# A change to a kernel

A Trainium2 kernel in raw Bass. Each change is traced through the code before it is run; then its result is given, and at the end why.

## The inputs

From the reference program:

~~~python
D_MODEL = 1024
BATCH = 1
SEQ = 256
DEPTH = 2
GRID_W = 64
CTX_LEN = 256
CONV_WIDTH = 3
D_CONV = 512
N_DIFF_HEADS = 4
DIFF_QK_DIM = 64
DIFF_V_DIM = 128
D_ATTN = N_DIFF_HEADS * DIFF_V_DIM
N_FOURIER_GROUPS = 8
FOURIER_GROUP = D_MODEL // N_FOURIER_GROUPS
D_FF = 4 * D_MODEL
Q_BLOCK = 128
ROPE_BASE = 10000.0
LN_EPS = 1e-6
SUBLN_EPS = 1e-5
DEEPNORM_ALPHA = (2.0 * DEPTH) ** 0.25
DEEPNORM_BETA = (8.0 * DEPTH) ** -0.25
N_EVEN = (DEPTH + 1) // 2
N_ODD = DEPTH // 2
COL_CONV = 3 * D_CONV
COL_Q = N_DIFF_HEADS * 2 * DIFF_QK_DIM
COL_K = N_DIFF_HEADS * 2 * DIFF_QK_DIM
COL_V = D_ATTN
Q0 = COL_CONV
K0 = Q0 + COL_Q
V0 = K0 + COL_K
D_IN = V0 + COL_V
N_MIXERS = 2
N_LAYERS_A = (DEPTH + 1) // 2
N_LAYERS_B = DEPTH // 2
FOX_HEADS = 16
FOX_HEAD_DIM = D_MODEL // FOX_HEADS
FOX_IN = 4 * D_MODEL + FOX_HEADS
RET_HEADS = 4
RET_QK_DIM = D_MODEL // RET_HEADS
RET_V_DIM = 2 * D_MODEL // RET_HEADS
RET_CHUNK = 128
N_GROUPS = 4
EXPERTS_PER_GROUP = 8
TOP_K = 2
EPS = 1e-6
def setup_inputs(seed=0):
    out = dict(first_inputs(seed))
    for name, value in second_inputs(seed + 1).items():
        if name != "x":
            out[name + "_2"] = value
    return out
def setup_inputs(seed=0):
    import zlib
    import numpy as np
    out = dict(_drawn_inputs(seed))
    spreads = {}
    factors = {'ada_b': 3.352,
     'lambda_qk': 6.393,
     'subln_g': 8.0,
     'ret_gn_gain_2': 5.215,
     'norm_mix_2': 3.089,
     'router_group_b_2': 5.549,
     'router_expert_b_2': 7.617,
     'norm_final_2': 2.88}
    for name, (base, spread) in spreads.items():
        noise = np.random.default_rng([zlib.crc32(name.encode()), seed]).standard_normal(out[name].shape)
        drawn = base * np.exp(spread * noise) if base else spread * noise
        out[name] = __import__('jax').numpy.asarray(drawn.astype(out[name].dtype))
    for name, factor in factors.items():
        out[name] = (out[name] * factor).astype(out[name].dtype)
    return out
~~~

## The kernel

This version passes the check below. Parts that the changes do not touch are left out, as marked.

~~~python
import math
from contextlib import ExitStack
import numpy as np
import concourse.bass as bass
from concourse import mybir
P = 128
D = 1024
KT = D // P
SEQ = 256
TT = SEQ // P
GRID_W = 64
DEPTH = 2
# ... lines 13 to 35 left out
RING = 4
BANKS = 8
SH1, SC1, G1, SH2, SC2, G2 = (KT * i for i in range(6))
CONSTS = {}
# ... lines 40 to 43 left out
    CONSTS[_name] = (_at, _n)
    _at += _n
N_CONST = _at
# ... lines 47 to 50 left out
VEC2 = {"ln_g": 0, "ln_b": 32, "mix": 64, "ffn": 80, "final": 96, "subln": 104, "conv": 105}
N_VEC2 = 117
ROW_ROUTER = 256
N_ROW = 256 + DEPTH * (GROUPS + E)
NR = GROUPS + E
# ... lines 56 to 78 left out
TILES = {}
_at = 0
for _name, _n in ([("vecs", 2), ("x", 4), ("ada_0", 2), ("z", 4), ("ada_fold_0", 2), ("ada_1", 2),
                   ("ada_fold_1", 2), ("w_in", 8), ("zc", 4), ("w_in_1", 8), ("rope_q", 2),
                   ("w_kv", 8), ("rope_k", 2), ("attn", len(ATTN)), ("mix", 8), ("post1_0", 2), ("mod2_0", 2), ("w1_0", 33), ("w2_0", 8),
                   ("post2_0", 2), ("fold_a", 2), ("mod1_1", 2), ("fold_b", 2), ("dft_in", 8), ("dft_out", 8), ("fourier", 8), ("post1_1", 2), ("fold_c", 1),
                   ("mod2_1", 2), ("w1_1", 33), ("w2_1", 8), ("post2_1", 2),
                   ("fox_norm", 1), ("forget", 1), ("fox_q", 8), ("fox_k", 8), ("fox_v", 4), ("fox_attn", len(FOX)), ("fox_out", 8),
# ... lines 87 to 93 stand in the diff
    f32, f32r, i32, u32 = mybir.dt.float32, mybir.dt.float32r, mybir.dt.int32, mybir.dt.uint32
    ALU, ACT, AX = mybir.AluOpType, mybir.ActivationFunctionType, mybir.AxisListType
    ds = bass.ds
    with ExitStack() as ctx:
        start_of = {}
        def sb(name, shape, dt=f32):
            start_of[name] = -(-nc.sbuf_base // 32) * 32
            return ctx.enter_context(nc.sbuf_tensor(name, shape, dt))[tuple(slice(None) for _ in shape)]
        sems = {}
        def S(name):
            if name not in sems:
                sems[name] = ctx.enter_context(nc.semaphore(name))
            return sems[name]
        dense_w = sb("dense_w", [P, RING, 2, D])
# ... lines 108 to 111 left out
        const = sb("const", [P, N_CONST])
        vec = sb("vec", [P, P + N_VEC2])
        mod = sb("mod", [P, DEPTH, 6 * KT, 2])
# ... lines 115 to 118 left out
        router_w = sb("router_w", [P, DEPTH, KT, NR])
        forget_w = sb("forget_w", [P, KT, FOX_HEADS])
        forget_b = sb("forget_b", [FOX_HEADS, 1])
        small = sb("small", [P, 136])
# ... lines 123 to 127 left out
        def part(t, at, *shape):
            n = int(np.prod(shape))
            v = t[:, at:at + n]
            if len(shape) == 2:
                return v.rearrange("p (a b) -> p a b", a=shape[0])
            if len(shape) == 3:
                return v.rearrange("p (a b c) -> p a b c", a=shape[0], b=shape[1])
            return v
        pieces = ew.rearrange("p (j a r n) -> p j a r n", j=PIECES // 2, a=2, r=2)
        wk = work[:, :]
# ... lines 138 to 175 left out
        w_low = parts("w_low", "dense_w", 0, [RING, 2, D])
# ... lines 177 to 195 left out
        fexp = [part(wk, 6144, 2, 384), part(wk, 9728, 2, 384)]
        fpT = part(wk, 6912, 2, 384)
# ... lines 198 to 203 stand in the diff
        xg_more = part(wk, 3072, KT, P)
        sil = part(wk, 4096, 512)
        hid = part(wk, 4608, 512)
        hidT = part(wk, 5120, 4, P)
        y_high = parts("y_high", "work", 5632, [D])
        y_low = parts("y_low", "work", 9728, [D])
# ... lines 210 to 213 left out
        pickT = parts("pickT", "work", 7680, [TT * P])
        slot_w = small[:, 92:93]
# ... lines 216 to 218 left out
        out_tok = part(wk, 8704, TT, D)
# ... lines 220 to 245 left out
        ffn_gain = sb("ffn_gain", [P, DEPTH * KT])
# ... lines 247 to 251 left out
        tile_ready = S("tile_ready")
# ... lines 253 to 256 left out
        rows_used = S("rows_used")
        def vcol(at):
            return vec[:, at:at + 1]
# ... lines 260 to 266 stand in the diff
                sc, sh = (SC1, SH1) if name[3] == "1" else (SC2, SH2)
                return lambda k: mcol(l, sc + k), lambda k: mcol(l, sh + k)
            at = 16 * l + 8 * (name[4] == "2")
            return lambda k: vcol(P + VEC2["ln_g"] + at + k), lambda k: vcol(P + VEC2["ln_b"] + at + k)
        def out_of(name, n):
            return S("normed"), KT * ALL_NORMS.index(name) + n
        PAIRED = ["mod2_0", "mod2_1", "fox_norm", "ret_norm"]
        def paired(part, name, n):
            return S(f"pair_{part}"), KT * PAIRED.index(name) + n
        def bank(t):
            return ps[t % BANKS]
        def wait_tile(eng, t):
            eng.wait_ge(tile_ready, t + 1)
        def wait_evac(eng, t):
            eng.wait_ge(evacuated[t % BANKS], t // BANKS + 1)
        def open_bank(pe, t, i=0):
            if t >= BANKS:
                pe.wait_ge(evacuated[t % BANKS], t // BANKS + i)
        def evac(ins, t):
            return ins.then_inc(evacuated[t % BANKS], 1)
        WEIGHTS = [("ada", [A["ada_w"][0][:, r * D:(r + 1) * D] for r in range(ADA_PE)], ["ada_0", "ada_1"])]
        WEIGHTS += [("w_in", [A["w_in"][0][:, i * D:(i + 1) * D] for i in range(3)], ["w_in", "w_in_1", "w_kv"]),
                    ("mix", [A["w_out_mix"][0]], ["mix"])]
        for l in range(DEPTH):
            WEIGHTS += [(f"w1_{l}", [A["mlp_w1"][l][:, i * D:(i + 1) * D] for i in range(4)], [(f"w1_{l}", 8 * i + i // 2) for i in range(4)]),
                        (f"w2_{l}", [A["mlp_w2"][l][i * D:(i + 1) * D, :] for i in range(4)], [None, None, None, f"w2_{l}"])]
# ... lines 293 to 316 left out
        for at, (name, i, j) in enumerate(CHUNKS):
# ... lines 318 to 332 left out
        def wait_used(sp, at):
            if LAST_TILE[at] is None:
                sp.wait_ge(rows_used, USED[at])
            else:
                wait_tile(sp, LAST_TILE[at])
        def wait_chunk(eng, at):
            eng.wait_ge(dense_in[at % RING], 16 * (at // RING + 1))
        def split_high(act, at, scale=1.0):
# ... lines 341 to 343 left out
            nc.scalar.activation(HIGH_OF[at], dense_w[:, at % RING], ACT.Copy, scale=scale).then_inc(S("w_high_ready"), 1)
        def split_low(dve, at, scale=None):
            dve.wait_ge(S("w_high_ready"), SPLIT_NO[at])
            high = HIGH_OF[at].bitcast(f32)
            if scale is None:
                ins = nc.vector.tensor_tensor(w_low[:, at % RING], dense_w[:, at % RING], high, ALU.subtract)
            else:
                ins = nc.vector.scalar_tensor_tensor(w_low[:, at % RING], dense_w[:, at % RING], scale, high, ALU.mult, ALU.subtract)
# ... lines 352 to 354 left out
        def load_ada(queue, q):
# ... lines 356 to 358 left out
            queue.dma_start(ada_w[q % HALVES], A["ada_w"][r // 6][k * P:(k + 1) * P, (r % 6) * D:(r % 6 + 1) * D]).then_inc(
# ... lines 360 to 364 left out
        def _(sp):
            def load(at):
                if at >= RING:
                    wait_used(sp, at - RING)
                sp.dma_start(dense_w[:, at % RING], SOURCE[at].rearrange("(k p) n -> p k n", p=P)).then_inc(dense_in[at % RING], 16)
            def load_experts(l, pair, j, swap=None):
                for a in range(2):
                    e = ds(2 * pair + a if swap is None else 2 * pair + swap if a == 0 else 2 * pair + 1 - swap, 1)
                    if j < KT // 2:
                        src = A["expert_w_gu_2"][l, e, j * 2 * P:(j + 1) * 2 * P, :]
                    else:
                        src = A["expert_w_down_2"][l, e, (j - KT // 2) * 2 * P:(j - KT // 2 + 1) * 2 * P, :]
                    sp.dma_start(pieces[:, j, a].rearrange("p r n -> p (r n)"), src.rearrange("e (p r) n -> p (e r n)", r=2)).then_inc(
                        expert_in[2 * j + a], 16)
            sp.dma_start(const[:, 0:N_FIRST], A["consts"][:, 0:N_FIRST]).then_inc(S("in_const"), 16)
            sp.dma_start(x_tok, A["x"][0].rearrange("(t p) d -> p t d", p=P)).then_inc(S("in_x"), 16)
            for at in range(chunk("w_in", 1, 0)):
                load(at)
            sp.dma_start(ctx_tok, A["ctx"][0].rearrange("(t p) d -> p t d", p=P)).then_inc(S("in_ctx"), 16)
            sp.dma_start(const[:, N_FIRST:], A["consts"][:, N_FIRST:]).then_inc(S("in_const_rest"), 16)
# ... lines 385 to 388 left out
            wait_tile(sp, TILES["fold_a"] + 1)
            sp.dma_start(dft, A["dft"]).then_inc(S("in_dft"), 16)
            for at in range(chunk("w1_1", 0, 0), chunk("ret_in", 0, 0)):
                load(at)
            wait_tile(sp, TILES["fox_attn"] + fox_tile(KT - 1, 5))
            for j in range(3):
                load_experts(0, 0, j)
            for l in range(DEPTH):
                wait_tile(sp, TILES["ret_out" if l else "fox_out"] + 7)
                for j in range(3 if l == 0 else 4, PIECES // 2):
                    load_experts(l, 0, j)
# ... lines 400 to 405 stand in the diff
                    for j in range(PIECES // 2):
                        sp.wait_ge(expert_used, PIECES * (PAIRS * l + i - 1) + 2 * j + 2)
                        load_experts(l, i, j, swap)
                if l == 0:
                    for q in range(4):
                        wait_evac(sp, TILES["combine_0"] + q)
                    sp.dma_start(decay, A["decay"].rearrange("p (a b) -> p a b", a=RET_HEADS)).then_inc(S("in_decay"), 16)
# ... lines 413 to 416 left out
                    wait_tile(sp, TILES["ret_g1"] + 7)
# ... lines 418 to 420 left out
            for t in range(TT):
                sp.wait_ge(S("out_act"), t + 1)
                sp.wait_ge(S("out_dve"), t + 1)
                sp.dma_start(out[0, t * P:(t + 1) * P, :], out_tok[:, t]).then_inc(S("out_stored"), 16)
            sp.wait_ge(S("out_stored"), 16 * TT)
        @block.tensor
        def _(pe):
            mm = nc.tensor.matmul
            ident = K("ident")
            def by_rows(name, i, tile, tiles, piece, ready=None, opens=True, closes=True):
                for j in range(RING):
# ... lines 432 to 435 left out
                    for n in range(tiles):
# ... lines 437 to 441 left out
                        if closes and j == RING - 1:
                            last.then_inc(tile_ready, 1)
# ... lines 444 to 467 left out
            def stat(t, weights, src, tiles, ready):
# ... lines 469 to 472 left out
                last.then_inc(tile_ready, 1)
            def squares_ready(name):
                def ready(k):
                    if k % 2 == 0:
                        pe.wait_ge(S("squares"), 4 * ALL_NORMS.index(name) + k // 2 + 1)
# ... lines 478 to 487 left out
            def rms_norm(name):
                stat(TILES[name], K("mean_d"), squares, KT, squares_ready(name))
                keep_warm(TILES[name] + 1, WARM)
# ... lines 491 to 494 left out
            nc.tensor.transpose(bank(t)[:, P:P + N_VEC2], vrow2[0:N_VEC2, :], ident[0:N_VEC2, 0:N_VEC2]).then_inc(tile_ready, 1)
            mm(bank(t + 1)[:, 0:N_ROW], K("ones")[0:1, :], rows_in[0:1, :], start=True, stop=True).then_inc(tile_ready, 1)
            def turn(name, src):
                for q in range(4):
# ... lines 499 to 504 left out
                    last.then_inc(tile_ready, 1)
            def fold_ada(t, *rotations):
                for x, r in enumerate(rotations):
# ... lines 508 to 511 left out
                    last.then_inc(tile_ready, 1)
            pe.wait_ge(S("in_x"), 16)
            turn("x", x_tok)
            def ada(r, then=None):
                for c in range(RING):
                    at = chunk("ada", r, c)
                    wait_chunk(pe, at)
                    for q in range(2):
# ... lines 520 to 526 left out
                        if c == RING - 1:
                            last.then_inc(tile_ready, 1)
# ... lines 529 to 532 left out
                for q in range(2):
# ... lines 534 to 539 left out
                    last.then_inc(tile_ready, 1)
# ... lines 541 to 563 left out
            def swapped(name, raw):
                for b in range(2):
# ... lines 566 to 569 left out
                    last.then_inc(tile_ready, 1)
# ... lines 571 to 582 left out
            for step in range(N_DIFF + 2):
                if step < N_DIFF:
                    pe.wait_ge(S("rope_q_out"), step // 2 + 1)
                    pe.wait_ge(S("rope_k_out"), step // 2 + 1)
                    for qt in range(TT):
                        for c in range(2):
                            t = T0 + diff_tile(step, 2 * qt + c)
                            open_bank(pe, t)
                            mm(bank(t)[:, :], qrot[c][:, step, qt * P:(qt + 1) * P], kall[:, step, :],
                               start=True, stop=True).then_inc(tile_ready, 1)
                if 1 <= step <= N_DIFF:
                    g = step - 1
                    for qt in range(TT):
# ... lines 596 to 600 left out
                        last.then_inc(tile_ready, 1)
# ... lines 602 to 608 left out
                    last.then_inc(tile_ready, 1)
                if step >= 2:
# ... lines 611 to 614 left out
                    mm(bank(t)[:, 0:SEQ], K("mean_v"), sq_o[g % 2], start=True, stop=True).then_inc(tile_ready, 1)
# ... lines 616 to 621 left out
            def mlp(l):
                layer_norm(f"post1_{l}", resid, lambda k: wait_evac(pe, TILES["mix" if l == 0 else "fourier"] + k),
                           fold_last if l else None)
                layer_norm(f"mod2_{l}", h, lambda k: pe.wait_ge(*out_of(f"post1_{l}", k + 1)))
# ... lines 626 to 636 left out
            layer_norm("mod1_1", h, lambda k: pe.wait_ge(*out_of("post2_0", k + 1)), lambda: fold_ada(TILES["fold_b"], 8, 9))
            pe.wait_ge(S("in_dft"), 16)
            for g in range(KT):
                t = TILES["dft_in"] + g
                pe.wait_ge(*out_of("mod1_1", g + 1))
# ... lines 642 to 645 left out
                last.then_inc(tile_ready, 1)
            for g in range(KT):
# ... lines 648 to 655 left out
                last.then_inc(tile_ready, 1)
# ... lines 657 to 666 left out
            for k in range(KT):
                pe.wait_ge(*out_of("fox_norm", k + 1))
                last = mm(bank(t)[0:FOX_HEADS, 0:SEQ], forget_w[:, k, :], u[:, k, :], start=k == 0, stop=k == KT - 1)
            last.then_inc(tile_ready, 1)
# ... lines 671 to 681 left out
            def gate_tile(n):
# ... lines 683 to 690 left out
                last.then_inc(tile_ready, 1)
            for step in range(FOX_HEADS // 2 + 1):
                if step < FOX_HEADS // 2:
                    for a in range(2):
# ... lines 695 to 700 left out
                        last.then_inc(tile_ready, 1)
                for n in FOX_GATES_AT.get(step, ()):
                    gate_tile(n)
                if step >= 1:
                    g = step - 1
                    for a in range(2):
# ... lines 707 to 711 left out
                        last.then_inc(tile_ready, 1)
# ... lines 713 to 723 left out
                    last.then_inc(tile_ready, 1)
            by_rows("fox_out", 0, TILES["fox_out"], 8, columns(fgate_high, fgate_low), lambda j: pe.wait_ge(S("fgate_low"), 2 * j + 2))
            def experts(l):
                out = TILES["ret_out" if l else "fox_out"]
                for q in range(4):
                    t = TILES[f"hn_{l}"] + q
                    tt, half = q % 2, q // 2
                    open_bank(pe, t)
                    for n in range(4):
# ... lines 733 to 735 left out
                        last = nc.tensor.transpose(apart, h[:, k, tt * P:(tt + 1) * P], ident)
                    last.then_inc(tile_ready, 1)
                t = TILES[f"router_{l}"]
                open_bank(pe, t)
# ... lines 740 to 742 left out
                        last = mm(bank(t)[:, tt * NR:(tt + 1) * NR], h[:, k, tt * P:(tt + 1) * P], router_w[:, l, k, :],
                                  start=k == 0 and tt == 0, stop=k == KT - 1 and tt == TT - 1)
# ... lines 745 to 753 stand in the diff
                open_bank(pe, t)
                pe.wait_ge(S("choices"), l + 1)
# ... lines 756 to 759 left out
                mm(bank(t)[:, 2 * E:3 * E], K("ones"), pick_e[:, 2, 1, :], start=False, stop=True).then_inc(tile_ready, 1)
# ... lines 761 to 773 left out
                def gather(half, source):
                    for k in range(4 * half, 4 * half + 4):
                        for tt in range(TT):
                            for x in (hn_high, hn_low):
                                last = mm(free[2 + half][:, (k % 4) * P:(k % 4 + 1) * P], x[:, tt, k * P:(k + 1) * P], source[:, tt, :],
                                          start=tt == 0 and x is hn_high, stop=tt == TT - 1 and x is hn_low)
# ... lines 780 to 782 left out
                def project(rows, loaded, used=None, first=SLOTS):
                    for k in range(KT):
# ... lines 785 to 789 left out
                        if used is not None:
                            last.then_inc(used, 1)
                    return last
                def down(loaded, used=None, first=SLOTS):
                    for f in range(4):
# ... lines 795 to 799 left out
                        if used is not None:
                            last.then_inc(used, 1)
                    return last
                def turn_pick(source, done):
                    for tt in range(TT):
                        last = nc.tensor.transpose(free[1][:, tt * P:(tt + 1) * P], source[:, tt, :], ident)
                    last.then_inc(done, 1)
                def turn_hidden(done):
# ... lines 808 to 814 stand in the diff
                                      start=False, stop=False)
                    return last
                def pending(count):
# ... lines 818 to 824 left out
                with pe.Fori(0, PAIRS) as i:
# ... lines 826 to 867 left out
                    pe.wait_ge(S("xg_act"), count + 1)
                    pe.wait_ge(S("xg_dve"), count + 1)
                    for first in (SLOTS, LARGE):
# ... lines 871 to 876 stand in the diff
            experts(0)
            rms_norm("ret_norm")
            for i, name in enumerate(("ret_q", "ret_k", "ret_v0", "ret_v1")):
                by_rows("ret_in", i, TILES[name], 4 if i in (2, 3) else 8, (tokens if i in (2, 3) else columns)(*second),
                        None if i else pairs_of("ret_norm"))
            pe.wait_ge(S("rotated"), 2)
            for hd in range(RET_HEADS):
                t = TILES["ret_scores"] + hd
                open_bank(pe, t)
# ... lines 886 to 889 left out
                last.then_inc(tile_ready, 1)
            for n in range(8):
                wait_evac(pe, TILES["ret_v0"] + n)
            for n in range(8):
                t = TILES["ret_pv"] + n
                hd = n // 2
                open_bank(pe, t)
# ... lines 897 to 902 left out
                last.then_inc(tile_ready, 1)
# ... lines 904 to 910 left out
                by_rows("ret_in", i, TILES[name], 8, columns(*second))
            for g in range(2):
                eight = slice(KT * g, KT * (g + 1))
# ... lines 914 to 928 stand in the diff
            def copy_out(t, dst, src, func=None, scale=1.0):
                wait_tile(act, t)
                return evac(fn(dst, src, func or ACT.Copy, scale=scale), t)
            def square(name, src, wait_piece):
                for p in range(4):
                    wait_piece(p)
                    fn(squares[:, 2 * p:2 * p + 2, :], src[:, 2 * p:2 * p + 2, :], ACT.Square).then_inc(S("squares"), 1)
            def deviation(dst, t, eps=0):
                wait_tile(act, t)
                at = CONSTS["eps"][0] + eps
                evac(fn(dst, bank(t)[:, 0:SEQ], ACT.Sqrt, bias=const[:, at:at + 1]), t)
            def ln_squares(name):
                square(name, centered, lambda p: act.wait_ge(S("centered"), 4 * NORMS.index(name) + p + 1))
# ... lines 942 to 945 left out
            def token_deviation(n, src):
                act.wait_ge(S("token_mean"), n + 1)
                for tt in range(TT):
                    last = fn(proj[:, 4 * tt:4 * tt + 4, :].rearrange("p k n -> p (k n)"), src[:, tt, :], ACT.Square,
                              bias=small[:, 66 + 8 * n + tt:67 + 8 * n + tt], accum_out=small[:, 68 + 8 * n + tt:69 + 8 * n + tt])
                last.then_inc(S("token_squares"), 1)
                act.wait_ge(S("token_squares"), n + 1)
                at = CONSTS["eps"][0]
                fn(small[:, 70 + 8 * n:72 + 8 * n], small[:, 68 + 8 * n:70 + 8 * n], ACT.Sqrt, scale=1.0 / D,
                   bias=const[:, at:at + 1]).then_inc(S("token_deviation"), 1)
            def ln_out(name, dst, done):
                scale, shift = norm_affine(name)
                for k in range(KT):
                    act.wait_ge(S("standardized"), KT * NORMS.index(name) + k + 1)
                    fn(dst[:, k, :], centered[:, k, :], ACT.Identity, scale=scale(k), bias=shift(k)).then_inc(S(done or "normed"), 1)
# ... lines 961 to 963 left out
            def rms_squares(name, wait_piece):
                square(name, h, wait_piece)
                deviation(rms_rstd, TILES[name])
            def added(name):
                return lambda p: [wait_evac(act, TILES[name] + n) for n in (2 * p, 2 * p + 1)]
            def high_of_u(name, where):
                for k in range(KT):
                    act.wait_ge(*out_of(name, k + 1))
                    fn(pairs[where][:, k, HIGH, :], u[:, k, :], ACT.Copy).then_inc(S("pair_high"), 1)
# ... lines 973 to 981 left out
            act.dma_start(vrow1, A["vec1"]).then_inc(S("in_small"), 16)
            act.dma_start(vrow2[0:N_VEC2, :], A["vec2"]).then_inc(S("in_small"), 16)
            act.dma_start(rows_in[:, :], A["rows"]).then_inc(S("in_small"), 16)
# ... lines 985 to 995 left out
            for k in range(KT):
                act.wait_ge(S("x_made"), k + 1)
                fn(uu_high[:, k, 0, :], uu[:, k, 0, :], ACT.Copy).then_inc(S("uu_high"), 1)
# ... lines 999 to 1010 left out
            for k in range(KT):
                wait_evac(act, TILES["zc"] + k // 2)
                fn(uu[:, k, 1, :], uu[:, k, 1, :], ACT.Identity, scale=mcol(0, SC1 + k, 1), bias=mcol(0, SH1 + k, 1)).then_inc(
                    S("uc_made"), 1)
            for k in range(KT):
                act.wait_ge(S("uc_made"), k + 1)
                fn(uu_high[:, k, 1, :], uu[:, k, 1, :], ACT.Copy).then_inc(S("uu_high"), 1)
# ... lines 1018 to 1032 left out
            for n in range(4):
                fn(cat_high[:, n, :], cat[:, n, :], ACT.Copy).then_inc(S("cat_high"), 1)
            def high_of_head(g):
                act.wait_ge(S("sub_out"), g + 1)
                fn(cat_high[:, 4 + g, :], cat[:, 4 + g, :], ACT.Copy).then_inc(S("cat_high"), 1)
            act.wait_ge(S("lam_sums"), 2)
            fn(small[:, 4:6], small[:, 0:2], ACT.Exp).then_inc(S("lam_exps"), 1)
            T0 = TILES["attn"]
            for step in range(N_DIFF + 2):
                if step < N_DIFF:
                    for n in range(4):
# ... lines 1044 to 1048 left out
                        evac(fn(expd[:, qt, c, :], bank(t)[:, :], ACT.Exp, bias=small[:, 16 + n:17 + n],
                                accum_out=small[:, 24 + n:25 + n]), t)
                if 1 <= step <= N_DIFF:
# ... lines 1052 to 1060 left out
                    fn(sq_o[g % 2], bank(t)[:, 0:SEQ], ACT.Square).then_inc(S("sub_squares"), 1)
# ... lines 1062 to 1076 left out
            def mlp(l):
# ... lines 1078 to 1083 left out
                def squared(i, p):
# ... lines 1085 to 1087 left out
                    fn(hidden[:, n:n + 2, LOW, :], hidden[:, n:n + 2, HIGH, :], ACT.Square).then_inc(S("hidden_square"), 1)
                    act.wait_ge(S("hidden_square"), 16 * l + 4 * i + p + 1)
                    fn(pairs["hidden"][:, n:n + 2, HIGH, :], hidden[:, n:n + 2, LOW, :], ACT.Copy).then_inc(S("hidden_high"), 1)
# ... lines 1091 to 1115 left out
            for g in range(KT):
                t = TILES["dft_out"] + g
                wait_tile(act, t)
                fn(spectrum_high[:, g, :], bank(t)[:, 0:SEQ], ACT.Copy).then_inc(S("spectrum_high"), 1)
# ... lines 1120 to 1124 left out
            rms_squares("fox_norm", lambda p: act.wait_ge(*out_of("post2_1", 2 * p + 2)))
# ... lines 1126 to 1130 left out
            fn(flog[:, 1, :], flog[:, 0, :], ACT.Exp, scale=-1.0).then_inc(S("forget_exp"), 1)
# ... lines 1132 to 1148 left out
            def high_of_gated(g):
                wait_evac(act, T1 + fox_tile(g, 4))
                fn(fgate_high[:, g, :], fgate[:, g, :], ACT.Copy).then_inc(S("fgate_high"), 1)
            T1 = TILES["fox_attn"]
            for step in range(FOX_HEADS // 2 + 1):
                if step < FOX_HEADS // 2:
                    for a in range(2):
# ... lines 1156 to 1160 left out
                        for qt, (c0, nk) in enumerate(((0, P), (P, SEQ))):
                            last = fn(fexp[step % 2][:, a, c0:c0 + nk], bank(t)[:, c0:c0 + nk], ACT.Exp,
                                      bias=small[:, at + qt:at + qt + 1], accum_out=small[:, at + 4 + qt:at + 5 + qt])
# ... lines 1164 to 1184 left out
            def experts(l):
                eps = const[:, CONSTS["eps"][0]:CONSTS["eps"][0] + 1]
                fn(small[:, 90:91], eps, ACT.Sqrt)
                for q in range(4):
                    wait_tile(act, TILES[f"hn_{l}"] + q)
                    at = 80 + 2 * (q // 2) + q % 2
                    fn(part(wk, 4096 + 512 * q, 512), bank(TILES[f"hn_{l}"] + q)[:, :], ACT.Square,
                       accum_out=small[:, at:at + 1]).then_inc(S("hn_moments"), 1)
                act.wait_ge(S("hn_stats"), 2 * l + 1)
                fn(small[:, 86:88], small[:, 84:86], ACT.Sqrt, scale=1.0 / D, bias=eps).then_inc(S("hn_moments"), 1)
                act.wait_ge(S("hn_stats"), 2 * l + 2)
                for q in range(4):
                    fn(hn_part(hn_high, q), bank(TILES[f"hn_{l}"] + q)[:, :], ACT.Copy, scale=small[:, 88 + q % 2:89 + q % 2]).then_inc(S("hn_high"), 1)
                for half in range(2):
                    fn(y_high[:, half * 512:(half + 1) * 512], const[:, 0:512], ACT.Copy, scale=0.0).then_inc(S("y_act"), 1)
                act.wait_ge(S("in_late"), 16 * 5)
                act.wait_ge(S("group_max"), l + 1)
                for tt in range(TT):
                    fn(rt[:, 0 + 4 * tt:4 + 4 * tt], lg[:, tt, 0:GROUPS], ACT.Exp, bias=rt[:, 8 + tt:9 + tt],
                       accum_out=rt[:, 10 + tt:11 + tt]).then_inc(S("group_exp"), 1)
# ... lines 1205 to 1213 left out
                def take_hidT(done):
                    fn(hidT, free[0][:, :].rearrange("p (f n) -> p f n", f=4), ACT.Copy).then_inc(done, 1)
                def take_y(done):
                    for half in range(2):
                        fn(y_high[:, half * 512:(half + 1) * 512], free[2 + half][:, :], ACT.Copy, scale=slot_w).then_inc(done, 1)
# ... lines 1219 to 1221 left out
                with act.Fori(0, PAIRS) as i:
# ... lines 1223 to 1242 left out
                    act.wait_ge(S("hidden_turned"), n + 1)
                    take_hidT(S("hidT_ready"))
# ... lines 1245 to 1250 stand in the diff
                    evac(fn(h[:, 2 * q:2 * q + 2, :], bank(t)[:, :].rearrange("p (k n) -> p k n", k=2), ACT.Copy), t)
            experts(0)
            split("ret_in", 0, 0)
            rms_squares("ret_norm", lambda p: wait_evac(act, TILES["combine_0"] + p))
            split("ret_in", 0, 1)
            high_of_u("ret_norm", "second")
# ... lines 1257 to 1273 left out
            for hd in range(RET_HEADS):
                wait_evac(act, TILES["gn_mean"] + hd)
                fn(rqk[:, 4 * hd:4 * hd + 4, :], ro[:, 4 * hd:4 * hd + 4, :], ACT.Square).then_inc(S("gn_squares"), 1)
# ... lines 1277 to 1282 left out
            def high_of_heads(g):
                for hd in (2 * g, 2 * g + 1):
                    act.wait_ge(S("ret_normed"), hd + 1)
                    for n in range(4 * hd, 4 * hd + 4):
                        fn(rgate_high[:, n, :], rgate[:, n, :], ACT.Copy).then_inc(S("rgate_high"), 1)
# ... lines 1288 to 1296 left out
            high_of_heads(1)
            split("ret_out", 0, 2)
            split("ret_out", 0, 3)
# ... lines 1300 to 1310 stand in the diff
            chain = S("dve_chain")
            n_chain = [0]
            def link(ins):
# ... lines 1314 to 1316 left out
            def over_tiles(v, n):
                return v.unsqueeze(1).broadcast_to([P, n, SEQ])
            def inv_std(dst, t):
                wait_evac(dve, t)
                link(V.reciprocal(dst, dst))
            def low_of_u(name, where):
                for k in range(KT):
                    dve.wait_ge(*out_of(name, k + 1))
# ... lines 1325 to 1330 left out
            def split_ahead(name, i, j, blocks, after=None):
# ... lines 1332 to 1334 left out
                elif after is not None:
# ... lines 1336 to 1339 left out
            def standardize(name, src, idle=None):
                t = TILES[name]
                wait_tile(dve, t)
                if NORMS.index(name):
                    dve.wait_ge(S("standardized"), KT * NORMS.index(name))
# ... lines 1345 to 1348 left out
                dve.wait_ge(S("centered"), 4 * NORMS.index(name) + 4)
# ... lines 1350 to 1386 left out
            def rms_norm(name, gain):
                inv_std(rms_rstd, TILES[name])
                for k in range(KT):
                    V.scalar_tensor_tensor(u[:, k, :], h[:, k, :], gain(k), rms_rstd, ALU.mult, ALU.mult).then_inc(S("normed"), 1)
# ... lines 1391 to 1398 left out
            for n in range(2):
                V.tensor_tensor_reduce(out=small[:, 64:128], in0=rowbc[:, 128 * n:128 * n + 64],
                                       in1=rowbc[:, 128 * n + 64:128 * n + 128], scale=1.0, scalar=0.0,
                                       op0=ALU.mult, op1=ALU.add, accum_out=small[:, n:n + 1]).then_inc(S("lam_sums"), 1)
                dve.wait_ge(S("lam_sums"), n + 1)
            def token_stats(n, src):
                at = 64 + 8 * n
                link(V.tensor_reduce(small[:, at:at + 2], src, AX.X, ALU.add))
                V.tensor_scalar(small[:, at + 2:at + 4], small[:, at:at + 2], -1.0 / D, None, ALU.mult).then_inc(S("token_mean"), 1)
# ... lines 1408 to 1449 left out
            def roped(name, b, raw, scale, at):
# ... lines 1451 to 1453 left out
                V.scalar_tensor_tensor(rope_b, raw, scale, cos, ALU.mult, ALU.mult).then_inc(S("rope_cos_part"), 1)
# ... lines 1455 to 1690 left out
            def experts(l):
# ... lines 1692 to 1698 left out
                dve.wait_ge(S("hn_moments"), 5 * l + 4)
                V.tensor_tensor(small[:, 84:86], small[:, 80:82], small[:, 82:84], ALU.add).then_inc(S("hn_stats"), 1)
                V.tensor_scalar(y_low, const[:, 0:D], 0.0, None, ALU.mult).then_inc(S("y_dve"), 1)
                V.tensor_scalar(pickT, const[:, 0:SEQ], 0.0, None, ALU.mult).then_inc(S("pick_wT_ready"), 1)
                dve.wait_ge(S("hn_moments"), 5 * l + 5)
                V.reciprocal(small[:, 88:90], small[:, 86:88]).then_inc(S("hn_stats"), 1)
                dve.wait_ge(S("hn_stats"), 2 * l + 2)
# ... lines 1706 to 1712 left out
                bias = rowbc[:, ROW_ROUTER + NR * l:ROW_ROUTER + NR * (l + 1)]
# ... lines 1714 to 1824 left out
                def take_pick_wT(done):
                    V.tensor_reduce(slot_w, free[1][:, 0:SEQ], AX.X, ALU.add)
                    V.tensor_scalar(pickT, free[1][:, 0:SEQ], 0.0, None, ALU.is_gt).then_inc(done, 1)
                def take_y(made, at, done):
                    for half in range(2):
                        dve.wait_ge(made, at + half + 1)
                        eight = slice(half * 512, (half + 1) * 512)
# ... lines 1832 to 1844 left out
                with dve.Fori(0, PAIRS) as i:
# ... lines 1846 to 1883 left out
                    take_xg(xg, S("xg_dve"))
                    dve.wait_ge(S("pick_turned"), n + 1)
                    weigh(pick_w, linked, S("pick_w_ready"))
# ... lines 1887 to 1892 stand in the diff
                    evac(V.tensor_copy(h[:, 2 * q:2 * q + 2, :], bank(t)[:, :].rearrange("p (k n) -> p k n", k=2)), t)
                for q in range(4):
                    wait_evac(dve, TILES[f"combine_{l}"] + q)
            experts(0)
            split("ret_in", 0, 0)
            rms_norm("ret_norm", lambda k: vcol(P + VEC2["mix"] + 8 + k))
            split("ret_in", 0, 1)
            low_of_u("ret_norm", "second")
# ... lines 1901 to 1922 left out
            dve.wait_ge(S("in_decay"), 16)
# ... lines 1924 to 1941 left out
            def gate_heads(g):
                for hd in (2 * g, 2 * g + 1):
                    four = slice(4 * hd, 4 * hd + 4)
# ... lines 1945 to 1963 left out
            split("ret_out", 0, 3)
            for j in range(RING):
# ... lines 1966 to 1976 stand in the diff
            for q in range(16):
                load_ada(pool, q)
            wait_tile(pool, TILES["w_in_1"] + 7)
            for c in range(2):
                other = slice((1 - c) * DIFF_QK, (2 - c) * DIFF_QK)
# ... lines 1982 to 1984 left out
            for l in range(DEPTH):
                pool.dma_start(router_w[:, l], A["router_w"][l].rearrange("(k p) n -> p k n", p=P)).then_inc(S("in_late"), 16)
            pool.dma_start(forget_w[:, :, :], A["fox_w_in_2"][0, :, 4 * D:4 * D + FOX_HEADS].rearrange(
                "(k p) n -> p k n", p=P)).then_inc(S("in_late"), 16)
            pool.dma_start(forget_b[:, :], A["fox_b_f_2"].rearrange("a n -> n a")).then_inc(S("in_late"), 16)
            for l in range(DEPTH):
                name = f"mod2_{l}"
                scale, shift = norm_affine(name)
                for k in range(KT):
                    pool.wait_ge(S("standardized"), KT * NORMS.index(name) + k + 1)
                    nc.gpsimd.tensor_scalar(u[:, k, :], centered[:, k, :], scale(k), shift(k), ALU.mult, ALU.add).then_inc(
# ... lines 1996 to 1999 left out
            pool.dma_start(ffn_gain[:, :].rearrange("p (k r) -> p k r", r=2),
                           A["vec2"][VEC2["ffn"]:VEC2["ffn"] + DEPTH * KT, :].rearrange("n q -> (n q)").rearrange(
# ... lines 2002 to 2022 left out
        at, n = CONSTS[name]
# ... lines 2024 to 2081 left out
def declare(nc, arrays):
    A = {k: nc.dram_tensor(f"in_{k}", v.shape, mybir.dt.from_np(v.dtype), kind="ExternalInput").ap()
         for k, v in arrays.items()}
    return A, nc.dram_tensor("out_0", (1, SEQ, D), mybir.dt.float32, kind="ExternalOutput").ap()
def kernel(**inputs):
# ... lines 2087 to 2090 left out
    A, out = declare(nc, arrays)
# ... lines 2092 to 2094 left out
~~~

## The check

Each version is built for the chip and then run in the instruction-level simulator with its race detector on. The run must end, and the outputs must be finite and agree with the reference within bounds. A version can fail by a data race, a semaphore race, a deadlock, NaN or inf, wrong values, a read of memory that it has not written, or a refusal by the build. The simulator fills memory that was never written with NaN and refuses most reads of bytes that still belong to an earlier tile.

## Change 1, to the kernel above

~~~diff
--- before.py
+++ after.py
@@ -87,7 +87,7 @@
                    ("hn_0", 4), ("router_0", 2), ("combine_0", 4),
                    ("ret_norm", 1), ("ret_q", 8), ("ret_k", 8), ("ret_v0", 4), ("ret_v1", 4), ("ret_scores", 4), ("ret_pv", 8), ("gn_mean", 4), ("gn_var", 4), ("ret_g0", 8), ("ret_g1", 8),
                    ("ret_out", 8), ("hn_1", 4), ("router_1", 2), ("combine_1", 4),
-                   ("final_norm", 1), ("final", 4)]):
+                   ]):
     TILES[_name] = _at
     _at += _n
 def build(nc, A, out):
@@ -198,6 +198,7 @@
         cum = part(wk, 8192, SEQ)[0:FOX_HEADS, :]
         ncum = part(wk, 8448, SEQ)[0:FOX_HEADS, :]
         flog = part(wk, 8704, 4, SEQ)[0:FOX_HEADS]
+        gain_row = dense_w[:, 0, 0, :]
         hn_high = parts("hn_high", "work", 0, [TT, D])
         hn_low = parts("hn_low", "u", 0, [TT, D])
         xg = part(wk, 2048, KT, P)
@@ -260,7 +261,7 @@
         def mcol(l, at, c=0):
             return mod[:, l, at, c:c + 1]
         NORMS = ["post1_0", "mod2_0", "post2_0", "mod1_1", "post1_1", "mod2_1", "post2_1"]
-        ALL_NORMS = NORMS + ["fox_norm", "ret_norm", "final_norm"]
+        ALL_NORMS = NORMS + ["fox_norm", "ret_norm"]
         def norm_affine(name):
             l = int(name[-1])
             if name.startswith("mod"):
@@ -400,6 +401,9 @@
                 if l == 0:
                     for j in range(RING):
                         load(chunk("ret_in", 0, j))
+                if l == DEPTH - 1:
+                    sp.dma_start(gain_row, A["vec2"][VEC2["final"]:VEC2["final"] + KT, :].rearrange("q n -> (q n)").unsqueeze(0).broadcast_to(
+                        [P, D])).then_inc(S("in_decay"), 16)
                 sp.wait_ge(S(f"more_known_{l}"), 1)
                 with sp.Fori(1, PAIRS) as i:
                     swap = sp.value_load(more_i[0:1, ds(i + 3 * PAIRS, 1)], min_val=0, max_val=1)
@@ -745,9 +749,14 @@
                 last.then_inc(tile_ready, 1)
                 A0 = TILES[f"combine_{l}"]
                 total, free = [bank(A0 + q) for q in range(4)], [bank(A0 + 4 + q) for q in range(4)]
+                by_tokens = l == DEPTH - 1
                 def take_h(q):
                     open_bank(pe, A0 + q)
-                    mm(total[q][:, :], ident, h[:, 2 * q:2 * q + 2, :].rearrange("p k n -> p (k n)"), start=True, stop=False)
+                    if by_tokens:
+                        for n in range(4):
+                            mm(total[q][:, n * P:(n + 1) * P], h[:, q % 2 * 4 + n, q // 2 * P:(q // 2 + 1) * P], ident, start=n == 0, stop=False)
+                    else:
+                        mm(total[q][:, :], ident, h[:, 2 * q:2 * q + 2, :].rearrange("p k n -> p (k n)"), start=True, stop=False)
                 take_h(0)
                 take_h(1)
                 t = TILES[f"router_{l}"] + 1
@@ -808,7 +817,16 @@
                     for f in range(4):
                         last = nc.tensor.transpose(free[0][:, f * P:(f + 1) * P], every_other(hid, f), ident)
                     last.then_inc(done, 1)
+                def add_tokens(q, stop=False):
+                    for y in (y_high, y_low):
+                        last = mm(total[q][:, :], pickT[:, q // 2 * P:(q // 2 + 1) * P], y[:, q % 2 * 512:(q % 2 + 1) * 512],
+                                  start=False, stop=stop and y is y_low)
+                    return last
                 def add_up():
+                    if by_tokens:
+                        for q in range(4):
+                            last = add_tokens(q)
+                        return last
                     for k in range(KT):
                         for y in (y_high, y_low):
                             last = mm(total[k // 2][:, (k % 2) * SEQ:(k % 2 + 1) * SEQ], y[:, k * P:(k + 1) * P], pickT,
@@ -871,6 +889,10 @@
                         with pe.If(first_rows == first):
                             down(loaded, expert_used, first)
                 pending((PAIRS + 1) * (l + 1))
+                if by_tokens:
+                    for q in range(4):
+                        add_tokens(q, True).then_inc(tile_ready, 1)
+                    return
                 add_up()
                 for q in range(4):
                     mm(total[q][:, 0:2], ident, zrow[:, 0:2], start=False, stop=True).then_inc(tile_ready, 1)
@@ -914,15 +936,6 @@
                 by_rows("ret_out", g, TILES["ret_out"], 8, columns(rgate_high[:, eight], rgate_low[:, eight]),
                         lambda j: pe.wait_ge(S("rgate_low"), KT * g + 2 * j + 2), g == 0, g == 1)
             experts(1)
-            rms_norm("final_norm")
-            pe.wait_ge(*out_of("final_norm", KT))
-            for q in range(4):
-                t = TILES["final"] + q
-                open_bank(pe, t)
-                for n in range(4):
-                    k = (q % 2) * 4 + n
-                    last = nc.tensor.transpose(bank(t)[:, n * P:(n + 1) * P], u[:, k, (q // 2) * P:(q // 2 + 1) * P], ident)
-                last.then_inc(tile_ready, 1)
         @block.scalar
         def _(act):
             fn = nc.scalar.activation
@@ -1245,6 +1258,9 @@
                     act.wait_ge(expert_used, PIECES * n + PIECES)
                     act.wait_ge(S("pick_wT_ready"), (PAIRS + 1) * l + i + 2)
                     take_y(S("y_act"))
+                if l == DEPTH - 1:
+                    fn(small[:, 90:91], eps, ACT.Sqrt)
+                    return
                 for q in (0, 2):
                     t = TILES[f"combine_{l}"] + q
                     wait_tile(act, t)
@@ -1300,11 +1316,18 @@
             for j in range(RING):
                 split("ret_out", 1, j)
             experts(1)
-            rms_squares("final_norm", lambda p: wait_evac(act, TILES["combine_1"] + p))
+            for q in range(4):
+                t = TILES["combine_1"] + q
+                wait_tile(act, t)
+                at = 80 + 2 * (q % 2) + q // 2
+                fn(part(wk, 512 * q, 512), bank(t)[:, :], ACT.Square, accum_out=small[:, at:at + 1]).then_inc(S("hn_moments"), 1)
+            act.wait_ge(S("hn_stats"), 5)
+            at = CONSTS["eps"][0]
+            fn(small[:, 86:88], small[:, 84:86], ACT.Sqrt, scale=1.0 / D, bias=const[:, at:at + 1]).then_inc(S("hn_moments"), 1)
+            act.wait_ge(S("hn_stats"), 6)
             for q in (0, 2):
-                t = TILES["final"] + q
-                wait_tile(act, t)
-                fn(out_tok[:, q // 2, 0:512], bank(t)[:, :], ACT.Copy).then_inc(S("out_act"), 1)
+                wait_evac(act, TILES["combine_1"] + q)
+                fn(out_tok[:, q // 2, 0:512], out_tok[:, q // 2, 0:512], ACT.Copy, scale=small[:, 88 + q // 2:89 + q // 2]).then_inc(S("out_act"), 1)
         @block.vector
         def _(dve):
             V = nc.vector
@@ -1887,6 +1910,8 @@
                     dve.wait_ge(S("added"), n + 1)
                     take_pick_wT(S("pick_wT_ready"))
                     take_y(S("y_act"), 2 * ((PAIRS + 1) * l + i + 1), S("y_dve"))
+                if l == DEPTH - 1:
+                    return
                 for q in (1, 3):
                     t = TILES[f"combine_{l}"] + q
                     wait_tile(dve, t)
@@ -1966,11 +1991,22 @@
                 split("ret_out", 1, j)
             add_to_h("ret_out")
             experts(1)
-            rms_norm("final_norm", lambda k: vcol(P + VEC2["final"] + k))
+            dve.wait_ge(S("in_decay"), 32)
+            for q in range(4):
+                t = TILES["combine_1"] + q
+                eight = slice(q % 2 * 512, (q % 2 + 1) * 512)
+                wait_tile(dve, t)
+                dve.wait_ge(S("hn_moments"), 10 + q + 1)
+                evac(V.tensor_tensor(out_tok[:, q // 2, eight], bank(t)[:, :], gain_row[:, eight], ALU.mult), t)
+            dve.wait_ge(S("hn_moments"), 14)
+            V.tensor_tensor(small[:, 84:86], small[:, 80:82], small[:, 82:84], ALU.add).then_inc(S("hn_stats"), 1)
+            dve.wait_ge(S("hn_moments"), 15)
+            V.reciprocal(small[:, 88:90], small[:, 86:88]).then_inc(S("hn_stats"), 1)
+            dve.wait_ge(S("hn_stats"), 6)
             for q in (1, 3):
-                t = TILES["final"] + q
-                wait_tile(dve, t)
-                V.tensor_copy(out_tok[:, q // 2, 512:1024], bank(t)[:, :]).then_inc(S("out_dve"), 1)
+                wait_evac(dve, TILES["combine_1"] + q)
+                V.tensor_scalar(out_tok[:, q // 2, 512:1024], out_tok[:, q // 2, 512:1024], small[:, 88 + q // 2:89 + q // 2], None,
+                                ALU.mult).then_inc(S("out_dve"), 1)
         @block.gpsimd
         def _(pool):
             pool.wait_ge(S("mod_ready"), 1)
~~~

### Trace

1. Hunks in order.
- TILES drops `final_norm` (1) and `final` (4), the last entries.
- `gain_row = dense_w[:, 0, 0, :]`: 1024 f32 columns in ring slot 0.
- ALL_NORMS drops its last name.
- SP adds a DMA of vec2 rows 96..103 into `gain_row` at l = 1, on `in_decay`.
- PE: `take_h`, `add_tokens`, `add_up` and the closing block take a token layout for l = 1, in the four `total` banks.
- PE: the `final_norm` statistics and final transposes go.
- ACT: `experts(1)` ends with a dummy Sqrt into small column 90; the tail does four Squares into work 0..2047, a Sqrt and two scaled copies.
- DVE: `experts(1)` returns early; the tail does four gain multiplies, a sum, a reciprocal and two scalings.

2. Do the removed tiles shift any number? The five tiles were last, so every earlier index stays. combine_1 still has four increments of `tile_ready`, one per q. `final_norm` was last in ALL_NORMS, so products such as `KT * ALL_NORMS.index(name)` keep their values. The printed waits on the removed tiles disappear with their producers.

3. Is slot 0 of `dense_w` free when SP writes it? `w_low` aliases `dense_w`, so PE reads it too. In the same l = 1 trip SP has already executed `wait_tile(sp, TILES["ret_out" if l else "fox_out"] + 7)`. `ret_out` closes only with g = 1 and j = 3; tile 7 is the last output tile of that row chunk. The Trainium skill says matmuls complete in program order (TensorE page), so all ret_out matmuls have finished. The ACT and DVE splits of those chunks precede the matmuls that use them.

4. Could `experts(1)` itself use slot 0? The l = 0 trip loads four `ret_in` chunks, which cover all four slots, before its expert loop. The same expert code therefore works beside live `dense_w` contents. No printed later load goes there at l = 1.

5. Can `in_decay` confuse its two transfers? Decay brings 16. DVE waits for 16 before the retention work, which feeds ret_out. The second DMA is issued only after ret_out + 7, so its increments cannot satisfy that earlier wait. The final `dve.wait_ge(S("in_decay"), 32)` requires both full counts.

6. Source shape and content: rows 96..103 times 128 give 1024 values, broadcast to 128 partitions. The old gain was `vcol(P + VEC2["final"] + k)`, the transpose of row 96 + k, hence the gain of feature 128k + p. The flat row has feature 128k + p at exactly that column. The source is DRAM and the destination is SBUF, both f32.

7. `take_h`, l = 1. q = 0 multiplies `h[:, 0..3, 0:128]` as stationary by ident, giving tokens 0..127 by features 0..511. q = 1 takes k = 4..7, and q = 2 and 3 take tokens 128..255. n = 0 has `start`; it clears the bits of the whole bank, and n = 1..3 then write different columns, where clear bits mean overwrite. The n = 0 data survives since no further start occurs. Each output is 128 columns within one 512-column bank.

8. Does q = 0 read h too early, now needing k = 0..3 rather than 0..1? The PE has already issued the hn transposes, which cover every h block, before `take_h(0)`. Their waits, in the left-out lines, must cover all blocks for the hn values themselves.

9. `add_tokens`. Stationary is `pickT[:, 128*(q//2) : +128]` (slots by tokens), and moving is y (slots by 512 features). The product is tokens by features, matching step 7 for all four q. High and low parts are both added. pickT and y keep their formats and only swap operand roles; 128 stationary and 512 moving columns are legal. Inside the loop all have start and stop False. `add_up` still returns the last matmul, so any attached increment follows all reads of pickT and y.

10. Closing block: `pending(...)` precedes it as before, then q = 0..3 each end with y_low and `tile_ready`. The removed zrow matmul added only zeros as the closer. Each bank gets its final high and low contribution before its increment.

11. The DVE output overlaps a live operand: `out_tok` covers work 8704..10751 and `y_low` covers 9728..10751. q = 0 writes 8704..9215 and q = 1 writes 9216..9727, outside y_low. q = 2 writes 9728..10239, the first y_low half, whose last reader is the q = 2 matmul. `wait_tile(dve, t)` closes it. q = 3's matmul reads 10240..10751, and DVE writes those only after tile q = 3. `y_high` is 5632..6655 and pickT 7680..7935, both clear.

12. The declarations of some pick buffers between are left out. Work for the expert pairs must have fed PE before these closing tiles, and the remaining printed matmul operands are pickT and y. No printed reader contradicts the reuse of 8704.

13. ACT writes Squares to work 0..2047 in pieces 0, 512, 1024, 1536. These overwrite hn_high. Its printed readers are the PE gathers, which precede the combine tiles. Each Square waits for its tile, so the overwrite comes after them; xg begins at 2048.

14. Counts. Each `experts` call adds 4 + 1 to `hn_moments`: 10 after two. Final Squares make 11..14. DVE's waits are 11, 12, 13, 14, then 14 again for the sum. `hn_stats` stands at 4; the sum makes 5, which ACT awaits; Sqrt makes moments 15, which DVE awaits; reciprocal makes 6, which both await. One engine increments each semaphore and there is no cyclic wait.

15. PSUM sharing: do ACT and DVE read the same bank together? DVE on bank q waits for moment 11 + q, the Square of that bank. ACT may then read bank q + 1, a different bank. PE by then writes only later total banks. The DVE multiply has one PSUM and one SBUF input.

16. Columns: q = 0,1,2,3 accumulate to small 80, 82, 81, 83. `80:82` plus `82:84` gives token tile 0 as 80 + 82 and tile 1 as 81 + 83. Scale 1/D and the same first eps entry form the deviation. Copies use 88 + q//2, correct for each tile. The dummy Sqrt uses column 90, beside but outside 88:90 and 92.

17. Same-engine reads: DVE reads its own products for q = 1 and 3. The Trainium skill warns that DRAIN does not make such a read safe (VectorE page); `wait_evac(dve, TILES["combine_1"] + q)` supplies the completion wait, and `hn_stats` 6 covers the reciprocal. ACT waits on the evacuations of 0 and 2 similarly. Each in-place operation maps identical elements.

18. Evacuation: at l = 1 the old ACT and DVE evacuations are skipped by both returns, and the new DVE loop increments each of four banks once, so the count t // 8 + 1 is reached. SP's store of t = 0 waits for out_act 1 and out_dve 1, that of t = 1 for 2 and 2, covering all four halves.

19. Weighing: values, counts and lifetimes agree. The riskiest new access is the q = 2 and 3 output over y_low, closed by the half-by-half tile order and `wait_tile(dve, t)`. Residual doubt lies in left-out aliases of work near 8704 and in left-out callers of `add_up`. The version is expected to pass.

Verdict before the run: it passes the check (chance of passing: 88 in 100).

### Result

The version passed the check. It also gave the right result on a Trainium2 chip.

## Why change 1 passed

A near version failed with a data race:

~~~text
PsumBankConflict: PSUM bank conflict (core 0): Activation READ(bank5) and the earlier DVE READ(bank5) both use PSUM bank 5, partitions 0-31, and nothing orders them: the earlier instruction is DVE instruction #1508 and engine Activation is only synchronized with DVE instructions through #1507.
Prior Instruction I-13671 : DVE TensorTensor wait:S[tile_ready]>=382 out=[dt.float32@work_set+8704:[[11776, 128], [1, 512]]] in=[dt.float32@bank5_set:[[512, 128], [1, 512]], dt.float32@dense_w_set:[[8192, 128], [1, 512]]] op=AluOpType.mult  update:S[evacuated_5]++1
[cut]
~~~

From that version to this one:

~~~diff
--- before.py
+++ after.py
@@ -1997,4 +1997,5 @@
                 eight = slice(q % 2 * 512, (q % 2 + 1) * 512)
                 wait_tile(dve, t)
+                dve.wait_ge(S("hn_moments"), 10 + q + 1)
                 evac(V.tensor_tensor(out_tok[:, q // 2, eight], bank(t)[:, :], gain_row[:, eight], ALU.mult), t)
             dve.wait_ge(S("hn_moments"), 14)
~~~

The weakest place is the tail, where two engines read the same four PSUM banks. ACT squares `bank(t)` and DVE multiplies the same `bank(t)` by `gain_row`. But for one line, both would start from the same event, since each would have only `wait_tile` on the PE's closing matmul. The line that separates them is `dve.wait_ge(S("hn_moments"), 10 + q + 1)`. Two calls of `experts` leave that semaphore at 10, so 11 + q is reached only when the Square of bank q completes. DVE on bank q can then overlap only ACT's Square of a later tile, which is in another bank.

The near version lacks exactly this line. Its message names a DVE TensorTensor with only `wait:S[tile_ready]>=382`, output at work+8704 and `dense_w_set` as second input. That is the gain multiply for q = 0, tile 381, and 381 % 8 = 5 gives bank5. The unordered Activation READ is likely the Square of that tile.

The rule comes from the message and from the Trainium skill's PSUM page, which agree: ScalarE and VectorE may not touch one bank and quadrant together, two reads included. The near version on a chip is not run.

The trace in hindsight. The forecast was right. Step 15 decided it: it names `hn_moments` 11 + q as what keeps ACT and DVE off one bank, and the near run confirms it. Step 19 ranked the output over `y_low` as riskier; that closes too.

Step 10 is false in "The removed zrow matmul": the line still stands, and at l = 1 the `return` bypasses it. Its "added only zeros" is a guess, since the contents of `zrow` are not printed; with `stop=True` on the `y_low` matmul nothing depends on it.

Recounted and correct: moments 10 to 15, stats 4 to 6, small columns 80, 82, 81, 83, `out_tok` 8704..10751.

Steps 3, 8 and 12 lean partly on left-out lines. The pass settles the doubts about aliases near 8704 and callers of `add_up` for the checker, and the chip gave the right result.

To carry over. When a change lets ScalarE and VectorE both read the same PSUM tile after one matmul signal, look for a wait from one reader to the other for each bank; a shared wait on the producer does not order two reads, and these collide as well.
